# A change to a kernel

A Trainium2 kernel in Tile. Each change is traced through the code before it is run; then its result is given, and at the end why.

## The inputs

From the reference program:

~~~python
D_MODEL = 1024
BATCH = 1
SEQ = 512
DEPTH = 1
SSD_INNER = 2 * D_MODEL
SSD_HEAD_DIM = 64
SSD_HEADS = SSD_INNER // SSD_HEAD_DIM
SSD_GROUPS = 8
SSD_HEADS_PER_GROUP = SSD_HEADS // SSD_GROUPS
SSD_STATE = 128
SSD_CONV = 4
SSD_CHUNK = 128
SSD_CONV_DIM = SSD_INNER + 2 * SSD_GROUPS * SSD_STATE
SC_WIDTH = D_MODEL
SC_KERNEL = 3
N_EXPERTS = 64
TOP_K = 8
N_EXPERT_GROUPS = 8
TOPK_EXPERT_GROUPS = 4
D_EXPERT = 256
ROUTED_SCALE = 2.5
MOE_BLOCK = 128
LN_EPS = 1e-5
RMS_EPS = 1e-5
ALPHA = (2.0 * DEPTH) ** 0.25
BETA = (8.0 * DEPTH) ** -0.25
_IN_SIZES = (SSD_INNER, SSD_CONV_DIM, SSD_HEADS, SC_WIDTH, SC_WIDTH, SC_WIDTH, D_MODEL, D_MODEL)
IN_COLS = int(sum(_IN_SIZES))
IN_SPLITS = [int(v) for v in np.cumsum(_IN_SIZES)[:-1]]
DEPTH_2 = 2
N_MIXERS = 2
N_A = (DEPTH_2 + 1) // 2
N_B = DEPTH_2 // 2
A_HEADS = 16
A_QK_DIM = 64
A_V_DIM = 64
A_KV_RANK = 256
IDX_HEADS = 8
IDX_DIM = 64
TOPK_MAX = 256
A_IN = A_SPLITS[-1] + IDX_HEADS
B_HEADS = 8
B_HEAD_DIM = 64
def setup_inputs(seed=0):
    out = dict(first_inputs(seed))
    for name, value in second_inputs(seed + 1).items():
        if name != "x":
            out[name + "_2"] = value
    return out
def setup_inputs(seed=0):
    import zlib
    import numpy as np
    out = dict(_drawn_inputs(seed))
    spreads = {}
    factors = {'ssd_conv_b': 8.0,
     'ssd_D': 8.0,
     'ssd_norm_w': 3.74,
     'ada_b_2': 3.578,
     'a_kv_norm_2': 8.0,
     'b_subln_2': 8.0}
    for name, (base, spread) in spreads.items():
        noise = np.random.default_rng([zlib.crc32(name.encode()), seed]).standard_normal(out[name].shape)
        drawn = base * np.exp(spread * noise) if base else spread * noise
        out[name] = __import__('jax').numpy.asarray(drawn.astype(out[name].dtype))
    for name, factor in factors.items():
        out[name] = (out[name] * factor).astype(out[name].dtype)
    return out
~~~

## The kernel

This version passes the check below. Parts that the changes do not touch are left out, as marked.

~~~python
import math
from contextlib import ExitStack
from itertools import chain
import numpy as np
import concourse.bass as bass
import concourse.tile as tile
from concourse import mybir
F32 = mybir.dt.float32
F32R = mybir.dt.float32r
BF16 = mybir.dt.bfloat16
I32 = mybir.dt.int32
AF = mybir.ActivationFunctionType
# ... lines 13 to 15 left out
DRAM = bass.MemoryType.DRAM
D = 1024
NE = 64
T = 512
NT = 4
# ... lines 21 to 25 left out
LAM_INIT = 0.8 - 0.6 * math.exp(-0.3)
# ... lines 27 to 36 left out
def layout(x):
# ... lines 38 to 52 left out
    z, xs, B, C, dt, sb, sc, sh, ga, gb = np.split(
# ... lines 54 to 81 left out
    gu = np.concatenate([f("w_gate")[0], f("w_up")[0]], axis=2)
    o["w_gu"] = np.ascontiguousarray(
        gu.reshape(64, 2, 4, 128, 512).transpose(0, 1, 3, 2, 4)).reshape(64, 2, 128, 2048)
# ... lines 85 to 90 left out
    q, ckv, iq, ik, iw = np.split(w, [1024, 1280, 1792, 1856], axis=1)
# ... lines 92 to 118 left out
def body(tc, ins, out, stop=None, dump=None):
    nc = tc.nc
    top = ExitStack()
    V, S, G, PE = nc.vector, nc.scalar, nc.gpsimd, nc.tensor
    def pool(st, name, bufs=1, **kw):
        return st.enter_context(tc.tile_pool(name=name, bufs=bufs, reuse_waits="tile", **kw))
    def dpool(st, name):
        return st.enter_context(tc.tile_pool(name=name, bufs=1, space=DRAM))
    def dma(dst, src):
        return nc.sync.dma_start(dst, src)
    with top:
        cp = pool(top, "const")
        pp = pool(top, "psum", space=PSUM)
        dr = dpool(top, "scratch")
# ... lines 133 to 138 left out
        def nm(s):
            uid[0] += 1
            return f"{s}_{uid[0]}"
        def rsqrt(p, v, n, scale, eps):
            def tile(s, dt=F32, bufs=2):
                return p.tile([128, n], dt, name="rs_" + s, tag=f"rs_{s}{n}", bufs=bufs)
# ... lines 145 to 149 left out
            for _ in range(3):
# ... lines 151 to 161 left out
        def split(raw, hi, lo, eng=V):
            S.copy(hi, raw)
            eng.tensor_sub(lo, raw, hi.bitcast(F32))
        class W:
            def __init__(self, st, raw=3, hl=4, own=True, **kw):
                self.p = pool(st, "wts", **kw)
                self.rp = self.p if own is True else own.rp
                self.raw, self.hl = raw, hl
            def half(self, src, eng=V):
                r = self.rp.tile([128, 1024], F32, tag="raw", bufs=self.raw, name="raw")
                dma(r, src)
                hi = self.p.tile([128, 1024], F32R, tag="hi", bufs=self.hl, name="hi")
                lo = self.p.tile([128, 1024], F32R, tag="lo", bufs=self.hl, name="lo")
                split(r, hi, lo, eng)
                return hi, lo
            def get(self, src, n=KT, eng=V):
                out = [], []
                c = 2048 // n
                for a in range(2):
                    for t, o in zip(self.half(src[:, a * 1024:(a + 1) * 1024], eng), out):
                        for k in range(n // 2):
                            o.append(t[:, k * c:(k + 1) * c])
# ... lines 184 to 202 left out
        def lin_six(ws, act):
            ps = [psum() for _ in range(4)] + [psum("sm", 2) for _ in range(2)]
# ... lines 205 to 207 left out
        def bn(p, xt, st=None):
# ... lines 209 to 226 left out
        def ada_acc(p, w, j, cs, eng, bufs, n, q, ab=1):
            acc = p.tile([128, 512], F32, tag="ada_acc", bufs=ab, name="ada_acc")
            for hf in range(8 // n):
# ... lines 230 to 232 left out
                for k in range(n):
                    kk = hf * n + k
                    if eng is G:
# ... lines 236 to 239 left out
                    elif kk == 0:
                        eng.tensor_scalar(acc, r[:, k, :], cs[:, 0:1], None, op0=OP.mult)
                    else:
                        eng.scalar_tensor_tensor(acc, r[:, k, :], cs[:, kk:kk + 1], acc,
# ... lines 244 to 248 left out
        waiting = []
        def mod_sum(keep=0):
# ... lines 251 to 263 left out
            if name not in modd:
                modd[name] = dr.tile([1, 6 * D], F32, name=f"mod_{name}")
# ... lines 266 to 270 left out
        def mod_unit(p, name, w, brow, bcol, cs, plus, j, eng, n=1):
            mod_sum()
            waiting.append((p, ada_acc(p, w, j, cs, eng, 1 + 2 * n, n, G, n), name, brow, bcol, plus, j))
        class Ahead:
# ... lines 275 to 280 left out
            def step(self):
# ... lines 282 to 284 left out
                if now:
                    (name, _, brow, bcol, cs, plus, j), rs = now
                    acc = self.p.tile([128, 512], F32, tag="ada_acc", bufs=self.sums, name="ada_acc")
                for n in range(4):
                    if new:
                        tiles.append(self.load(new, n))
# ... lines 291 to 296 left out
                if now:
                    waiting.append((self.p, acc, name, brow, bcol, plus, j))
                self.now = (new, tiles) if new else None
        def mod(name, sec):
            return modd[name][:, sec * D:(sec + 1) * D]
        tok = cp.tile([128, 1 + NT], I32, name="tok")
        G.iota(tok[:, 0:1], pattern=[[0, 1]], base=T, channel_multiplier=1)
        G.iota(tok[:, 1:], pattern=[[128, NT]], base=0, channel_multiplier=1)
# ... lines 305 to 309 left out
        hst = top.enter_context(ExitStack())
# ... lines 311 to 315 left out
        wst = top.enter_context(ExitStack())
        w = W(wst, raw=3, hl=4)
        ssd = top.enter_context(ExitStack())
# ... lines 319 to 321 left out
        with ExitStack() as st:
            p = pool(st, "p0", side="right")
            E = mybir.EngineType
            st.enter_context(tc.manual_schedule(engines={E.DVE, E.Activation, E.Pool, E.PE}))
            x0 = []
            for i in range(NT):
                t = p.tile([128, D], F32, name=f"x{i}")
                dma(t, ins["x"][i * 128:(i + 1) * 128, :])
                x0.append(t)
            class Ada:
                def __init__(self, j):
                    self.j, self.raw, self.n = j, [], 0
                    for n in range(4):
                        self.raw.append(p.tile([128, 2, 512], F32, name="w_ada", bufs=8))
                        dma(self.raw[n], ins["w_ada"][j, n // 2][:, n % 2 * 2:n % 2 * 2 + 2, :])
                    self.sums = [p.tile([128, 512], F32, name="sum" + n, bufs=2) for n in "ab"]
                def part(self, n):
                    (a, b), r = self.sums, self.raw[n]
# ... lines 340 to 376 left out
            def turn_x(i):
                xn = p.tile([128, D], F32, name="xn0", bufs=2)
# ... lines 379 to 414 left out
            first_w = w.get(ins["w_in"][0], eng=G)
# ... lines 416 to 431 left out
            split(wdt, wdh, wdl)
        if stop == "h":
            return dump(locals())
        xp = pool(top, "xres", side="right")
        ma = [xp.tile([128, 2, T], F32, tag=f"x{k}", name=f"ma{k}") for k in range(NT)]
        ma = [ma[k // 2][:, k % 2, :] for k in range(KT)]
        with ssd as st:
# ... lines 439 to 452 left out
            with ExitStack() as s2:
# ... lines 454 to 482 left out
            split(dA, dAh, dAl)
# ... lines 484 to 492 left out
            ap_ = pool(st, "ada", side="right")
# ... lines 494 to 499 left out
            def conv_silu(ps, ti, dst):
# ... lines 501 to 505 left out
                th = sp.tile([128, T], F32, tag="cvt", bufs=2, name="cvt")
                S.activation(th, acc, AF.Tanh)
                V.scalar_tensor_tensor(dst, th, 1.0, acc, op0=OP.add, op1=OP.mult)
# ... lines 509 to 514 left out
            def project(g):
# ... lines 516 to 523 left out
                for a in range(2):
                    t = sp.tile([128, T], F32, tag=f"xs{a}", bufs=2, name=f"xs{a}")
                    conv_silu(lin_a(wx, a, hT), 2 * g + a, t)
                    r["x"].append(t)
                    yield
                wz = w.get(ins["w_in"][g * 3 + 2])
                Dr = r["D"] = sp.tile([128, 4], F32, tag="Dr", bufs=2, name="Dr")
# ... lines 531 to 543 left out
            def scan(g):
                r = group.pop(g)
                xs, BT, CT, Dr, gg = r["x"], r["B"], r["C"], r["D"], r["z"]
# ... lines 547 to 621 left out
                for a in range(2):
# ... lines 623 to 627 left out
                    hi = yp.tile([128, T], F32R, tag=f"ynh{kk % 8}", name="ynh")
                    lo = yp.tile([128, T], F32R, tag=f"ynl{kk % 8}", name="ynl")
                    S.activation(hi, ps, AF.Copy, scale=nrm[:, kk:kk + 1])
                    V.scalar_tensor_tensor(lo, ps, nrm[:, kk:kk + 1], hi.bitcast(F32),
                                           op0=OP.mult, op1=OP.subtract)
                    yn[0][kk], yn[1][kk] = hi, lo
            def output(half):
                act = [t[half * 8:half * 8 + 8] for t in yn]
                for mc in range(4):
                    tg, ps = [], []
                    if half:
                        wg = w.get(ins["w_in"][24 + 12 + mc])
                        for a in range(2):
# ... lines 641 to 643 left out
                            tg.append(t)
                            yield
                    wy = w.get(ins["w_ssd_out"][half * 4 + mc])
                    for a in range(2):
                        ps.append(lin_a(wy, a, act, 6, stop=False))
# ... lines 649 to 659 left out
            def run(gen, n=None):
                for _ in range(n or 1000):
# ... lines 662 to 664 left out
            def ada(eng):
                if len(units) > 12:
                    mod_unit(ap_, *units.pop(0), eng)
            run(project(0))
            for g in range(8):
# ... lines 670 to 672 left out
                for n, _ in enumerate(scan(g)):
# ... lines 674 to 677 left out
                for n, _ in enumerate(fill):
# ... lines 679 to 683 left out
        def row(p, tag, src, **kw):
            r = p.tile([128, D], F32, name=tag, tag=tag, **kw)
            load_row(r, src)
            return r
        h2d = dr.tile([T, D], F32, name="h2d")
        x1d = dr.tile([T, D], F32, name="x1d")
        Rd = dr.tile([T + 128, D], F32, name="Rd")
        Td = dr.tile([T * 64, 2], F32, name="Td")
        listst = top.enter_context(ExitStack())
        lists = pool(listst, "lists", side="right")
        mid = top.enter_context(ExitStack())
        mg = pool(mid, "merged", side="right")
        actT = ([mg.tile([128, T], F32R, name=f"ah{k}") for k in range(KT)],
                [mg.tile([128, T], F32R, name=f"al{k}") for k in range(KT)])
        adast = ExitStack()
        ap_ = pool(adast, "ada2", side="right")
        with ExitStack() as st:
# ... lines 701 to 715 left out
            pad = ap_.tile([128, 4, NE, 2], F32, name="pad")
            V.memset(pad, 0.0)
            V.tensor_copy(pad.bitcast(I32)[:, :, :, 0],
                          tok[:, 0:1][:, :, None].to_broadcast([128, 4, NE]))
# ... lines 720 to 735 left out
            order = ExitStack()
            E = mybir.EngineType
            order.enter_context(tc.manual_schedule(engines={E.DVE, E.Activation, E.Pool}))
            more = Ahead(ap_, units, 5)
            more.step()
            for ip in range(4):
                us = []
                for a in range(2):
# ... lines 744 to 756 left out
                    us.append(u)
# ... lines 758 to 761 left out
                for a in range(2):
# ... lines 763 to 765 left out
                    split(us[a], vh[i], vl[i])
            for mc in range(4):
                if mc == 3:
                    adast.close()
                    wxst = top.enter_context(ExitStack())
                    wx = W(wxst, hl=4, own=w, side="right")
                wg = next(ws)
                tg = []
                for a in range(2):
# ... lines 775 to 777 left out
                    tg.append(t)
# ... lines 779 to 792 left out
            order.close()
            first_w = [wx.get(ins["w_o"][c], n=2, eng=G) for c in range(2)]
        def token_tiles():
            return [xp.tile([128, D], F32, tag=f"x{i}", name=f"x{i}") for i in range(NT)]
        xt = token_tiles()
        for i, t in enumerate(xt):
# ... lines 799 to 801 left out
        def out_proj(src, act, i, cache, nk=KT, eng=V):
            while src is not None and len(cache) < 4:
                cache.append(w.get(src[len(cache)], n=2, eng=eng))
# ... lines 805 to 813 left out
        def residual(p, ps, i, g, alpha, acc=None):
            t = p.tile([128, D], F32, tag="rt", bufs=4, name="res")
# ... lines 816 to 820 left out
        def stats(p, src, st=None):
# ... lines 822 to 844 left out
        cnt = cp.tile([128, NE], I32, name="cnt")
# ... lines 846 to 848 left out
        with ExitStack() as st:
            p = pool(st, "o1")
            rw = p.tile([128, KT, NE], F32, tag="rt", bufs=4, name="rw")
            dma(rw, ins["router_w"])
            rwh = p.tile([128, KT, NE], F32R, name="rwh")
            rwl = p.tile([128, KT, NE], F32R, name="rwl")
            split(rw, rwh, rwl)
            rb = p.tile([128, NE], F32, name="rb")
            load_row(rb, ins["router_bias"])
            ei = p.tile([128, NE], F32, name="ei")
            G.iota(ei, pattern=[[1, NE]], base=1, channel_multiplier=0,
                   allow_small_or_imprecise_dtypes=True)
# ... lines 861 to 865 left out
            def small(name, shape=(128, NE), dt=F32, p=p, bufs=2):
                return p.tile(list(shape), dt, name=name, bufs=bufs)
            def logits(i):
                s = slice(i * 128, (i + 1) * 128)
                lg = psum("sm", 2)[:, :NE]
# ... lines 871 to 874 left out
            def choose(i, lg):
# ... lines 876 to 898 left out
                mr, sel, gate = small("mr", bufs=1), small("sel"), small("gate")
# ... lines 900 to 902 left out
                selb.append(p.tile([128, NE], BF16, name=f"selb{i}"))
                V.tensor_copy(selb[i], sel)
                gsum = small("gsum", (128, 1))
                V.tensor_tensor_reduce(gate, sg, sel, 1.0, 0.0, OP.mult, OP.add, gsum)
                V.reciprocal(gsum, gsum)
                return sel, gate, gsum
            def place(i, sel, gate, gsum):
                q = psum("sm", 2)[:, :NE]
# ... lines 911 to 916 left out
                r8, ix = small("r8", (128, 8)), small("ix", (128, 8), I32, lists, 4)
                V.max(r8, rk)
                V.tensor_scalar_add(ix, r8, -1.0)
                pl = small("pl", (128, 8, 2), F32, lists, 4)
                V.tensor_copy(pl.bitcast(I32)[:, :, 0], tok[:, i + 1:i + 2].to_broadcast([128, 8]))
                V.tensor_scalar(gate, gate, gsum, 2.5, op0=OP.mult, op1=OP.mult)
                for j in range(8):
                    jk = small("jk", bufs=1)
                    V.scalar_tensor_tensor(jk, rk, r8[:, j:j + 1], gate, op0=OP.is_equal,
                                           op1=OP.mult, accum_out=pl[:, j, 1:2])
                for j in range(8):
                    d = G.indirect_dma_start(
                        out=Td, out_offset=bass.IndirectOffsetOnAxis(ap=ix[:, j:j + 1], axis=0),
                        in_=pl[:, j, :], in_offset=None)
                    for o_ in sc:
                        tc.declare_no_dep(d.ins, o_.ins, reason="other rows")
                    sc.append(d)
            g1 = row(p, "g1", mod("m1", 2))
            l1g = row(p, "l1g", ins["ln1_g"])
            l1b = row(p, "l1b", ins["ln1_b"])
            s2 = row(p, "s2", mod("m1", 4))
            b2 = row(p, "b2", mod("m1", 3))
            cache = first_w
            def norms(i, ps):
                sm = p.tile([128, 2], F32, name="sm", bufs=2)
                t = residual(p, ps, i, g1, ALPHA, sm[:, 0:1])
                for src, a, b, dst in ((t, l1g, l1b, xt[i]), (xt[i], s2, b2, t)):
                    nb = p.tile([128, 3], F32, name="nb3", bufs=2)
                    V.tensor_scalar(nb[:, 0:1], sm[:, 0:1], -1.0 / D, None, op0=OP.mult)
                    S.activation(dst, src, AF.Square, bias=nb[:, 0:1], accum_out=nb[:, 1:2])
                    r = rsqrt(p, nb[:, 1:2], 1, 1.0 / D, LN_EPS)
                    if i < 2:
                        V.tensor_mul(nb[:, 2:3], nb[:, 0:1], r)
                        S.activation(t, src, AF.Identity, scale=r, bias=nb[:, 2:3])
                        G.tensor_mul(t, t, a)
                        r = 1.0
                    else:
                        V.scalar_tensor_tensor(t, src, nb[:, 0:1], a, op0=OP.add, op1=OP.mult)
                    V.scalar_tensor_tensor(dst, t, r, b, op0=OP.mult, op1=OP.add,
                                           accum_out=sm[:, 0:1])
                dma(h2d[i * 128:(i + 1) * 128, :], t)
                dma(x1d[i * 128:(i + 1) * 128, :], xt[i])
                return t
            with tc.manual_schedule(engines={mybir.EngineType.PE}):
                t, lg, ch = {}, {}, {}
                def product(i):
                    t[i] = norms(i, out_proj(ins["w_o"], actT, i, cache, eng=G))
                def after(i):
                    to_hT(p, t[i], i)
                    lg[i] = logits(i)
                    ch[i] = choose(i, lg[i])
                for i in range(3):
                    product(i)
                after(0)
                product(3)
                wsh = [w.get(ins[n][0], eng=G) for n in ("sh_gate", "sh_up")]
                place(0, *ch[0])
                after(1)
                psh = [psum() for _ in range(4)]
                lin_half(wsh, hT, 0, psh, (0,))
                place(1, *ch[1])
                lin_half(wsh, hT, 0, psh, (1,))
                after(2)
                lin_half(wsh, hT, 0, psh, (2,))
                place(2, *ch[2])
                lin_half(wsh, hT, 0, psh, (3,))
                after(3)
                lin_half(wsh, hT, 1, psh, (0,))
                place(3, *ch[3])
                lin_half(wsh, hT, 1, psh, (1, 2, 3))
            q = psum("sm", 2)[:, :NE]
            for j in range(NT):
                PE.matmul(q, one_b, selb[j], start=(j == 0), stop=(j == NT - 1))
            V.tensor_copy(cnt, q)
        wxst.close()
        mid.close()
        if stop == "x1":
            return dump(locals())
        moe = top.enter_context(ExitStack())
        mp = pool(moe, "moe", side="right")
# ... lines 997 to 1027 stand in the diff
                a_h = p.tile([128, T], F32R, name=f"sah{m}")
                a_l = p.tile([128, T], F32R, name=f"sal{m}")
                S.activation(a_h, th, AF.Copy, scale=0.5)
                V.scalar_tensor_tensor(a_l, th, 0.5, a_h.bitcast(F32), op0=OP.mult,
                                       op1=OP.subtract)
# ... lines 1033 to 1038 stand in the diff
                for n in range(2):
                    S.copy(y[:, n * 512:(n + 1) * 512], ps[n])
                dma(Rd[i * 128:(i + 1) * 128, :], y)
# ... lines 1042 to 1066 stand in the diff
                G.indirect_dma_start(out=buf[0:n, :], out_offset=None, in_=h2d,
                                     in_offset=index(b, e, n), bounds_check=T - 1,
                                     oob_is_err=False)
            def scatter(e, b, y, n=128):
                G.indirect_dma_start(out=Rd, out_offset=index(b, e, n), in_=y[0:n, :],
                                     in_offset=None, compute_op=OP.add)
            def rows(e):
                return G.value_load(cnt[0:1, e:e + 1], min_val=0, max_val=T)
            def fewest(e, f, *a):
                n = rows(e)
                def choose(lo, hi):
                    if hi - lo == 16:
                        return f(e, 0, *a, hi)
                    mid = (lo + hi) // 2
                    with tc.If(n > mid) as c:
                        choose(mid, hi)
                    with c.Else():
                        choose(lo, mid)
                choose(0, 128)
            def first_rows(e):
                fewest(e, gather, xg[e % 3])
            def more_rows(e):
                with tc.If(rows(e) > 128):
                    gather(e, 1, xg[3 + e % 2])
            class Rows:
                hi, lo = (p.tile([128, KT, 128], F32R, name=n) for n in ("xh", "xl"))
                def __init__(self, buf, banks):
                    self.buf, self.banks = buf, banks
                def turn(self):
                    for k in range(KT):
                        PE.transpose(self.banks[k // 4][:, k % 4 * 128:(k % 4 + 1) * 128],
                                     self.buf[:, k * 128:(k + 1) * 128], ident)
                def halves(self):
                    for kh, ps in enumerate(self.banks):
                        hi, lo = (t[:, kh * 4:kh * 4 + 4].rearrange("p k t -> p (k t)")
                                  for t in (self.hi, self.lo))
                        S.copy(hi, ps)
                        V.tensor_sub(lo, ps, hi.bitcast(F32))
            def gate_up(gu, x, ps):
# ... lines 1106 to 1111 stand in the diff
                a = ea[min(b, 1)]
                S.activation(a, ps[:, :256], AF.Tanh, scale=0.5)
                V.scalar_tensor_tensor(a, a, 1.0, ps[:, :256], op0=OP.add, op1=OP.mult)
                V.scalar_tensor_tensor(a, a, tt[:, b, e, 1:2], ps[:, 256:512], op0=OP.mult,
                                       op1=OP.mult)
                return a
            def act_t(a, pt):
                for z in range(2):
                    PE.transpose(pt[:, z * 128:(z + 1) * 128], a[:, z * 128:(z + 1) * 128], ident)
            def act_halves(pt):
                hi, lo = aT
                S.activation(hi, pt[:, :256], AF.Copy, scale=0.5)
                V.scalar_tensor_tensor(lo, pt[:, :256], 0.5, hi.bitcast(F32), op0=OP.mult,
                                       op1=OP.subtract)
            def down(w, pair):
                for n, ps in enumerate(pair):
                    c = slice(n * 512, (n + 1) * 512)
                    for z in range(2):
                        s = slice(z * 128, (z + 1) * 128)
                        mm3(ps, aT[0][:, s], aT[1][:, s], w[0][z][:, c], w[1][z][:, c], z == 0, z == 1)
            def down_out(pair, y):
                for n, ps in enumerate(pair):
                    S.copy(y[:, n * 512:(n + 1) * 512], ps)
            def rows_out(x="", n=1):
                return p.tile([128, D], F32, tag="ey" + x, bufs=n, name="ey")
            def more_blocks(e, x, y, b=2):
                x.turn()
                if b == 2:
                    with tc.If(rows(e) > 384):
                        gather(e, 3, x.buf)
                x.halves()
                gate_up(gu[e], x, bank_x)
                act(bank_x, e, b)
                act_t(ea[1], bank_y)
                act_halves(bank_y)
                down(dn[e], (bank_x, bank_y))
                down_out((bank_x, bank_y), y)
                scatter(e, b, y)
                if b == 2:
# ... lines 1151 to 1158 stand in the diff
                    more_rows(e)
            xT = Rows(xg[0], [psum("tr", 2) for _ in range(2)])
            xT.turn()
            xT.halves()
            E = mybir.EngineType
            bank_g, *pair, bank_x = (psum() for _ in range(4))
            bank_t, bank_y = (psum("sm", 2) for _ in range(2))
            for t in (*pair, bank_t, bank_y):
                V.memset(t, 0.0)
            y = None
            def count(e):
                return nc.values_load(cnt[0:1, e:e + 1], min_val=0, max_val=T,
                                      engines=[E.PE, E.Activation, E.DVE, E.Pool])
            def hint(e):
                if e < NE:
                    tc.mark_branch_hint_location(f"first{e}", counts[e] > 128, [E.PE])
            counts = {0: count(0)}
            hint(0)
            for e in range(NE + 2):
                if e == NE:
# ... lines 1179 to 1185 stand in the diff
                        dma(spare[4 + i // 2][:, i % 2 * D:(i % 2 + 1) * D],
                            x1d[i * 128:(i + 1) * 128, :])
                    g2, *lnr = spare[0][:, :D], spare[0][:, D:], spare[1][:, :D]
                    ts, x1 = ([spare[j + i // 2][:, i % 2 * D:(i % 2 + 1) * D] for i in range(NT)]
                              for j in (2, 4))
                    hot = spare[1][:, D:]
                if e < NE:
                    fetch(e + 1, 2)
                    fetch(e + 2, 0)
                    fetch(e + 2, 1)
                    n = counts[e]
                    if e + 1 < NE:
                        counts[e + 1] = count(e + 1)
                    gate_up(gu[e], xT, bank_g)
                if e + 3 < NE:
                    first_rows(e + 3)
                if 0 < e <= NE:
                    act_halves(bank_t)
# ... lines 1204 to 1210 stand in the diff
                        y = rows_out(n=2)
                        down_out(pair, y)
                        fewest(e - 2, scatter, y)
                    else:
                        for n, ps in enumerate(pair):
                            c = slice(n * 512, (n + 1) * 512)
                            V.tensor_mul(yl[e - NE][:, c], ps, g2[:, c])
                if e == NE:
                    down(dn[e - 1], pair)
                if e >= NE:
                    for i in range(e - NE, NT, 2):
                        V.tensor_mul(ts[i], ts[i], g2)
                        V.scalar_tensor_tensor(ts[i], x1[i], ALPHA, ts[i], op0=OP.mult, op1=OP.add)
                if e >= NE:
                    continue
                last = e == NE - 1
                if not last:
                    halve(e + 1, 0)
                    xT = Rows(xg[(e + 1) % 3], [psum("tr", 2) for _ in range(2)])
                    gu1 = [hl_tiles()]
                a = act(bank_g, e, 0)
                yx = rows_out("x")
                x = Rows(xg[3 + e % 2], (bank_x, bank_y))
                with tc.If(n > 128, label=f"first{e}") as c:
                    hint(e + 1)
                    x.turn()
                    with tc.If(rows(e) > 256):
                        gather(e, 2, x.buf)
                    x.halves()
                    if e:
                        down(dn[e - 1], pair)
                    gate_up(gu[e], x, bank_x)
                    if not last:
                        halve_to(gu1, e + 1, 1, 0)
                        xT.turn()
                    act(bank_x, e, 1)
                    if not last:
                        xT.halves()
                    act_t(a, bank_t)
                    act_t(ea[1], bank_y)
                    act_halves(bank_y)
                    down(dn[e], (bank_x, bank_y))
                    down_out((bank_x, bank_y), yx)
                    scatter(e, 1, yx)
                    with tc.If(n > 256):
                        more_blocks(e, x, yx)
                        if not last:
                            xT.halves()
                with c.Else():
                    hint(e + 1)
                    if not last:
                        xT.turn()
                        xT.halves()
                    if e:
                        down(dn[e - 1], pair)
                    act_t(a, bank_t)
                    if not last:
                        halve_to(gu1, e + 1, 1, 0)
                if not last:
                    gu1.append(hl_tiles())
                    halve_to(gu1, e + 1, 1, 1)
                    del raws[e + 1, 1]
                    add_halves(gu1, e + 1, 1)
                if last:
                    for j in range(2):
                        V.tensor_copy(toki[:, j:j + 1], tt.bitcast(I32)[:, 0, NE - 2 + j, 0:1])
                        V.tensor_scalar(hot[:, j * T:(j + 1) * T], tokrow, toki[:, j:j + 1], None,
# ... lines 1278 to 1283 stand in the diff
        hp = pool(hst, "hact2")
        hh_t = hp.tile([128, KT, T], F32R, name="hhi2")
        hl_t = hp.tile([128, KT, T], F32R, name="hlo2")
        hhi, hlo = ([t[:, k, :] for k in range(KT)] for t in (hh_t, hl_t))
        hT = (hhi, hlo)
        w = W(hst, raw=2, hl=8)
        def norm_rows(p, n, name=None, sc=0, sh=0, rows=None, tags=("lg", "lb"), **kw):
            if rows:
                lg, lb = rows
            else:
                lg = row(p, tags[0], ins["ln_g_2"][n:n + 1], **kw)
                lb = row(p, tags[1], ins["ln_b_2"][n:n + 1], **kw)
            if name is None:
                return lg, lb, None, None
            A, B = (hp.tile([128, KT], F32, name=nm("AB")) for _ in range(2))
            m = modc[name]
            G.tensor_mul(A, lnc[:, 0, n, :], m[:, sc * KT:(sc + 1) * KT])
            G.tensor_mul(B, lnc[:, 1, n, :], m[:, sc * KT:(sc + 1) * KT])
            G.tensor_add(B, B, m[:, sh * KT:(sh + 1) * KT])
            return lg, lb, A, B
        def finish(p, t, i, rows, bufs=4, st=None):
            lg, lb, A, B = rows
            xn = t
            if t is xt[i]:
                xn = p.tile([128, D], F32, name="xn", tag="rt", bufs=bufs)
            r, b = st or stats(p, t)
            if A is not None:
                S.activation(xn, t, AF.Identity, scale=r, bias=b)
                to_hT(p, xn, i, A, B)
                e = G if i < NT - 1 else V
                e.tensor_mul(xt[i], xn, lg)
                e.tensor_add(xt[i], xt[i], lb)
                return
            for n in range(2):
                c = slice(n * 512, (n + 1) * 512)
                S.activation(xn[:, c], t[:, c], AF.Identity, scale=r, bias=b)
                e = G if i < NT - 1 else V
                e.tensor_mul(xt[i][:, c], xn[:, c], lg[:, c])
                e.tensor_add(xt[i][:, c], xt[i][:, c], lb[:, c])
                dma(out[i * 128:(i + 1) * 128, c], xt[i][:, c])
        with ExitStack() as st:
            p = pool(st, "comb")
            rows = norm_rows(p, 4, "l0", 1, 0, lnr)
            xt = token_tiles()
            E = mybir.EngineType
            st.enter_context(tc.manual_schedule(engines={E.DVE, E.Activation, E.Pool, E.PE}))
            first_w = [w.get(ins["a_w_in"][0])]
            def total(i, ps):
                sb = p.tile([128, 2, 6], F32, name="bn_c", bufs=2)
                for n in range(2):
                    c = slice(n * 512, (n + 1) * 512)
                    for j in range(2):
                        PE.matmul(ps[n], hot[:, j * T + i * 128:j * T + (i + 1) * 128], yl[j][:, c],
                                  start=j == 0, stop=False)
                for n in range(2):
                    c = slice(n * 512, (n + 1) * 512)
                    PE.matmul(ps[n], ident, ts[i][:, c], start=False, stop=True)
                    V.bn_stats(sb[:, n, :], ps[n])
                return ps, stats(p, None, sb)
            def normed(i, ps, st):
                r, b = st
                for n in range(2):
                    S.activation(ts[i][:, n * 512:(n + 1) * 512], ps[n], AF.Identity, scale=r, bias=b)
                to_hT(p, ts[i], i, *rows[2:])
            def keep_x(i, e, j=None):
                if j is not None:
                    after = p.tile([128, 1], F32, name="after", bufs=3)
                    G.tensor_copy(after, hl_t[:, KT - 1, j * 128 + 127:j * 128 + 128].bitcast(F32))
                e.tensor_mul(xt[i], ts[i], rows[0])
                e.tensor_add(xt[i], xt[i], rows[1])
            ps = total(0, [psum("sm", 2) for _ in range(2)])
            ps1 = total(1, [psum() for _ in range(2)])
            normed(0, *ps)
            ps2 = total(2, [psum() for _ in range(2)])
            normed(1, *ps1)
            keep_x(0, G, 1)
            first = [psum() for _ in range(4)]
            ps = total(3, [psum("sm", 2) for _ in range(2)])
            lin_half(first_w, hT, 0, first, (0, 1))
            first_w.append(w.get(ins["a_w_in"][1]))
# ... lines 1364 to 1371 left out
        moe.close()
        listst.close()
# ... lines 1374 to 1395 left out
        def out_norm(w_src, l, sub, rows_src):
            with ExitStack() as st:
# ... lines 1398 to 1404 left out
        def attend(n, engines, *parts):
            with tc.manual_schedule(engines=engines):
                for u in range(2 * n + max(d for _, d in parts)):
# ... lines 1408 to 1422 left out
        with ExitStack() as att:
            with ExitStack() as st:
                for d in latest.values():
                    st.enter_context(tc.issue_after(d.ins))
# ... lines 1427 to 1432 left out
                with ExitStack() as s2:
# ... lines 1434 to 1469 left out
                    def columns():
                        for z in range(2):
# ... lines 1472 to 1479 left out
                            cT[0].append(h_)
                            cT[1].append(l_)
                        yield
                    def queries(cs):
                        for c in cs:
                            wc = w.get(ins["a_w_in"][3 + c], eng=V)
# ... lines 1486 to 1491 left out
                    def scores():
                        for i in range(1, NT):
# ... lines 1494 to 1511 left out
                            for _ in range(16):
# ... lines 1513 to 1519 left out
                    with tc.manual_schedule(engines={mybir.EngineType.PE}):
                        more = chain(latents(), queries([0, 1]), columns(), queries([2, 3]))
                        for _ in range(2):
                            next(more)
                        for _ in scores():
                            for _ in range(1):
                                next(more, None)
                        for _ in more:
                            pass
                    kT = [ap.tile([128, T], F32, tag=f"k{k}", name=f"k{k}") for k in range(KT)]
                    vv = [ap.tile([128, D], F32, tag=f"v{i}", name=f"v{i}") for i in range(NT)]
                    wk = w.get(ins["a_w_uk"][0], n=2, eng=G)
# ... lines 1532 to 1534 left out
                    wv = w.get(ins["a_w_uv"][0], n=2, eng=G)
# ... lines 1536 to 1577 left out
        def mlp(l, rows_src, units=()):
            with ExitStack() as st:
# ... lines 1580 to 1587 left out
                for qd in range(4):
                    for c in range(4):
# ... lines 1590 to 1592 left out
                        if qd == 0 and c < 3:
# ... lines 1594 to 1596 left out
                            todo = list(enumerate(lin_six(first, hT)))
                        else:
                            todo = [(c * 2 + a, None) for a in range(2)]
                        for k, ps in todo:
# ... lines 1601 to 1604 left out
                            split(r, f1[0][k], f1[1][k])
                    cache = []
                    for c in range(4):
                        cache.append(w.get(ins["mlp_w2"][l, qd * 4 + c], n=2))
# ... lines 1609 to 1613 left out
                    for i in range(NT):
# ... lines 1615 to 1617 left out
                        t = p.tile([128, D], F32, name="res", tag="rt", bufs=3)
# ... lines 1619 to 1633 left out
        with ExitStack() as att:
            with ExitStack() as st:
# ... lines 1636 to 1638 left out
                vv = [ap.tile([128, D], F32, name=f"v{i}") for i in range(NT)]
# ... lines 1640 to 1643 left out
                with ExitStack() as s2:
# ... lines 1645 to 1654 left out
                    def unit(j):
                        mod_sum(1)
                        name, wt, brow, bcol, cs, plus, _ = units[j]
                        waiting.append((q_, ada_acc(q_, wt, j, cs, V, 4, 1, G, 3), name, brow, bcol,
                                        plus, j))
                    todo = list(enumerate(lin_six([w.get(ins["b_w_in"][c]) for c in range(3)], hT)))
# ... lines 1661 to 1703 left out
                def exps(b, h):
# ... lines 1705 to 1708 left out
                    for i, c in both(b):
                        for m, P in enumerate(pq):
# ... lines 1711 to 1719 left out
                def outs(b, h):
                    PT, k = PTs.pop((b, h)), h % 4
                    if k == 0:
                        ots[b, h // 4] = ([bp.tile([128, 4, 128], F32, name="ot", bufs=4) for _ in range(2)],
                                          bp.tile([128, 2, 4], F32, name="ssq", bufs=2))
                    ot, ssq = ots[b, h // 4]
                    for a, (i, c) in enumerate(both(b)):
# ... lines 1727 to 1740 left out
                def out_turn(b, h):
                    if h % 4 == 3:
                        for a, (i, c) in enumerate(both(b)):
# ... lines 1744 to 1754 left out
def kernel(**inputs):
# ... lines 1756 to 1761 left out
    out = nc.dram_tensor("out_0", (T, D), F32, kind="ExternalOutput").ap()
# ... lines 1763 to 1765 left out
    return r.results[0]["out_0"].reshape(1, T, D)
~~~

## The check

Each version is built for the chip and then run in the instruction-level simulator with its race detector on. The run must end, and the outputs must be finite and agree with the reference within bounds. A version can fail by a data race, a semaphore race, a deadlock, NaN or inf, wrong values, a read of memory that it has not written, or a refusal by the build. The simulator fills memory that was never written with NaN and refuses most reads of bytes that still belong to an earlier tile. Tile gives a tile its slot at its first write; tiles of one tag take their slots in the order in which the code first writes them, while other ready work may be reordered; a deadlock over slots is found when the kernel is built.

## Change 1, to the kernel above

~~~diff
--- before.py
+++ after.py
@@ -997,31 +997,48 @@
         raws = {}
         ahead = []
         def fetch(e, a):
-            if e < NE:
+            if e < NE and (e, a) not in ahead:
                 ahead.append((e, a))
                 if len(ahead) > 2 and ahead[-3] in raws:
                     nc.sync.value_load(raws[ahead[-3]][0:1, 0:1].bitcast(I32))
-                r = raws[e, a] = mp.tile([128, 2048], F32, tag="raw", bufs=7, name="raw")
+                r = raws[e, a] = mp.tile([128, 2048], F32, tag="raw", bufs=8, name="raw")
                 dma(r, ins["w_dn"][e] if a == 2 else ins["w_gu"][e, a])
         tt = mp.tile([128, 4, NE, 2], F32, name="tt")
         xg = [*xt, mp.tile([128, D], F32, name="xg")]
         G.memset(xg[4], 0.0)
-        tokrow = mp.tile([128, T], F32, name="tokrow")
-        G.iota(tokrow, pattern=[[1, T]], base=0, channel_multiplier=0,
-               allow_small_or_imprecise_dtypes=True)
         toki = mp.tile([128, 2], F32, name="toki")
+        gst = top.enter_context(ExitStack())
+        gp = pool(gst, "gate", side="right")
+        gu, dn = {}, {}
+        def hl_tiles(a=1):
+            q, x, n = (ep, "", 8) if a else (gp, "a", 3)
+            return [q.tile([128, 1024], F32R, tag=t + x, bufs=n, name=t + x) for t in ("hi", "lo")]
+        def halve_to(ts, e, a, z, eng=V):
+            split(raws[e, a][:, z * 1024:(z + 1) * 1024], *ts[z], eng)
+        def add_halves(ts, e, a):
+            for z in ts:
+                for o, t in enumerate(z):
+                    if a < 2:
+                        gu.setdefault(e, ([], []))[o].extend([t[:, 0:512], t[:, 512:1024]])
+                    else:
+                        dn.setdefault(e, ([], []))[o].append(t)
+        def halve(e, a, engs=(V, V)):
+            ts = [hl_tiles(a), hl_tiles(a)]
+            for z in range(2):
+                halve_to(ts, e, a, z, engs[z])
+            add_halves(ts, e, a)
+            del raws[e, a]
         with ExitStack() as st:
             p = pool(st, "route")
-            for e in range(2):
-                for a in range(3):
-                    if (e, a) < (1, 2):
-                        fetch(e, a)
+            for n in range(8):
+                fetch(n // 3, n % 3)
             G.dma_start(tt.rearrange("p b e t -> p b (e t)"),
                         Td.rearrange("(b s e) t -> s b (e t)", b=4, s=128))
             sh = ([], [])
+            ths = p.tile([128, D], F32, name="shy", bufs=2)
             for m in range(2):
                 pg, pu = psh[m], psh[2 + m]
-                th = p.tile([128, T], F32, name=f"sth{m}")
+                th = ths[:, m * T:(m + 1) * T]
                 S.activation(th, pg, AF.Tanh, scale=0.5)
                 V.scalar_tensor_tensor(th, th, 1.0, pg, op0=OP.add, op1=OP.mult)
                 V.tensor_mul(th, pu, th)
@@ -1033,6 +1050,8 @@
                 sh[0].append(a_h)
                 sh[1].append(a_l)
             wsd = w.get(ins["sh_down"][0], n=2)
+            halve(0, 0)
+            fetch(2, 2)
             for i in range(NT):
                 ps = out_proj(None, sh, i, [wsd], nk=2)
                 y = p.tile([128, D], F32, name="shy", bufs=2)
@@ -1042,25 +1061,7 @@
         wst.close()
         hst.close()
         with ExitStack() as st:
-            p = pool(st, "exp")
-            gu, dn = {}, {}
-            def hl_tiles():
-                return [p.tile([128, 1024], F32R, tag=t, bufs=11, name=t) for t in ("hi", "lo")]
-            def halve_to(ts, e, a, z, eng=V):
-                split(raws[e, a][:, z * 1024:(z + 1) * 1024], *ts[z], eng)
-            def add_halves(ts, e, a):
-                for z in ts:
-                    for o, t in enumerate(z):
-                        if a < 2:
-                            gu.setdefault(e, ([], []))[o].extend([t[:, 0:512], t[:, 512:1024]])
-                        else:
-                            dn.setdefault(e, ([], []))[o].append(t)
-            def halve(e, a, engs=(V, V)):
-                ts = [hl_tiles(), hl_tiles()]
-                for z in range(2):
-                    halve_to(ts, e, a, z, engs[z])
-                add_halves(ts, e, a)
-                del raws[e, a]
+            p = ep = pool(st, "exp")
             def index(b, e, n):
                 return bass.IndirectOffsetOnAxis(ap=tt.bitcast(I32)[0:n, b, e, 0:1], axis=0)
             def gather(e, b, buf, n=128):
@@ -1106,6 +1107,9 @@
                 for k in range(KT):
                     mm3(ps, x.hi[:, k, :], x.lo[:, k, :], gu[0][k], gu[1][k], k == 0, k == KT - 1)
                 return ps
+            tokrow = p.tile([128, T], F32, name="tokrow")
+            G.iota(tokrow, pattern=[[1, T]], base=0, channel_multiplier=0,
+                   allow_small_or_imprecise_dtypes=True)
             ea = [p.tile([128, 256], F32, name=f"ea{b}") for b in range(2)]
             aT = [p.tile([128, 256], F32R, name=n) for n in ("ah", "al")]
             def act(ps, e, b):
@@ -1151,8 +1155,7 @@
                     with tc.If(n > 384):
                         more_blocks(e, x, y, 3)
             st.enter_context(tc.manual_schedule())
-            for a in range(2):
-                halve(0, a)
+            halve(0, 1)
             for e in range(3):
                 first_rows(e)
                 if e < 2:
@@ -1179,7 +1182,7 @@
                     for i in range(NT):
                         dma(ts[i], Rd[i * 128:(i + 1) * 128, :])
                 if e == NE - 1:
-                    spare = [mp.tile([128, 2048], F32, tag="raw", bufs=7, name="raw") for _ in range(6)]
+                    spare = [mp.tile([128, 2048], F32, tag="raw", bufs=8, name="raw") for _ in range(6)]
                     for j, src in enumerate((mod("m1", 5), ins["ln2_g"], ins["ln2_b"])):
                         load_row(spare[j // 2][:, j % 2 * D:(j % 2 + 1) * D], src)
                     for i in range(NT):
@@ -1204,7 +1207,7 @@
                 if e < NE:
                     halve(e, 2)
                 if e == NE:
-                    yl = mp.tile([128, 2048], F32, tag="raw", bufs=7, name="raw")
+                    yl = mp.tile([128, 2048], F32, tag="raw", bufs=8, name="raw")
                     yl = [yl[:, j * D:(j + 1) * D] for j in range(2)]
                 if e > 1:
                     if e < NE:
@@ -1278,6 +1281,7 @@
                                         op0=OP.is_equal)
                 if e + 2 < NE:
                     more_rows(e + 2)
+        gst.close()
         if stop == "ffn":
             return dump(locals())
         hst = top.enter_context(ExitStack())
~~~

### Trace

1. The diff, hunk by hunk.
 - `fetch`: skips a pair already in `ahead`; tag "raw" goes from 7 to 8 slots of 8192 bytes per partition.
 - `tokrow` and its iota move from `mp` to `p`/`ep` ("exp").
 - New right-side pool "gate" (`gst`, `gp`). `hl_tiles`, `halve_to`, `add_halves` and `halve` move up. Tiles of a == 0 go to `gp`, tags "hia"/"loa", 3 slots; all others go to `ep`, tags "hi"/"lo", 8 slots (formerly one pair of tags with 11).
 - Route: eight fetches replace five; the two `sth` tiles become halves of one "shy" tile; `halve(0, 0)` and `fetch(2, 2)` are added after `wsd`.
 - Exp: `p = ep = pool(st, "exp")`; `halve(0, 1)` replaces the loop over a.
 - `spare` and `yl`: 8 slots. `gst.close()` is added after the experts.

2. Fetch order. The range gives (0,0),(0,1),(0,2),(1,0),(1,1),(1,2),(2,0),(2,1): eight tiles in eight slots, then (2,2) after `halve(0, 0)` has read (0,0). At e=0 all three fetches are skipped by the guard. At e=1, `fetch(2, 2)` is skipped, then (3,0) and (3,1) come as tiles 9 and 10 and need (0,1) and (0,2), halved by `halve(0, 1)` and by `halve(e, 2)` at e=0. In general tile (e+2,1) has index 3e+7 and needs index 3e-1 = (e-1,2), halved one trip before. The slots suffice.

3. Does `value_load` of `ahead[-3]` miss or block? For (2,2) it is (2,0), still in `raws` and being loaded by an earlier DMA. For (e+1,2) in the steady state it is (e+1,0), which is halved later in that trip. Nothing it waits for lies behind it.

4. End of the raw ring. The fetches use 192 tiles. At e=63 `spare[0]`, `spare[1]`, `spare[4]` and `spare[5]` are written first; the earlier raws have been halved except (63,2), which is halved in the same trip. At e=64, `ts` writes `spare[2]` and `spare[3]`, then `yl` makes seven live tiles. Eight slots hold them.

5. Names and operands. Is `ep` read before it exists? `halve(0, 0)` calls `hl_tiles(0)`, and the conditional evaluates `(gp, "a", 3)` only, so `ep` is not touched in the route section. `halve(0, 1)` runs after `p = ep = pool(st, "exp")`. `tokrow` is written by its iota before the loop and read at e=63, inside the same `with`. Moving it changes no operand kind: the write is by GpSimd into SBUF.

6. `ths` is [128, 1024] and `th = ths[:, m * T:(m + 1) * T]` covers 0:512 and 512:1024, each written by the Tanh before it is read. The `y` tiles share tag "shy" with 2 slots; `ths` has its last read before the `y` loop, so its slot can return.

7. Pool nesting. On the right, "gate" lies over "moe"; `gst.close()` runs before `moe.close()`. The left "route" pool ends before `wst.close()` and `hst.close()`. Order holds. Space: raw grows by 8192 bytes, and 8 + 3 pairs equal the former 11 pairs; the whole total depends on pools left out, so it cannot be formed.

8. Slots of "hia"/"loa", by hand. In the route section `halve(0, 0)` writes two hi and two lo tiles for z=0 and z=1. `add_halves` puts them in `gu[0]` as entries k=0..3. Slots used: 2 of 3.

9. At e=0, `gate_up(gu[e], xT, bank_g)` reads all eight k entries. Then comes `halve(e + 1, 0)` with e+1 = 1: two more "hia" tiles. The z=0 tile takes the third slot. The z=1 tile is the fourth and needs one of `gu[0]`'s tiles released. Question: is the gate_up just issued the last reader of `gu[0]`?

10. It is not. Inside `with tc.If(n > 128, label=f"first{e}") as c:` stands `gate_up(gu[e], x, bank_x)`, and its body `mm3(ps, x.hi[:, k, :], x.lo[:, k, :], gu[0][k], gu[1][k], ...)` runs over `range(KT)`, so it reads entries 0..3. `more_blocks` reads `gu[e]` again. A tile's release depends on all its accessors, so both `gu[0]` tiles stay held until that If, which the code writes after `halve(e + 1, 0)`. Whether the branch would be taken at run time does not matter, since the instructions are traced.

11. Could the second half of `halve(1, 0)` be put after the If? `st.enter_context(tc.manual_schedule())` has no engine list and precedes the expert loop; elsewhere an explicit list names particular engines, and here the order written is held for all. The blocked write is `S.copy(hi, raw)` for z=1 on ScalarE. The If holds ScalarE and VectorE work too: `x.halves()`, `act(bank_x, e, 1)`. So the copy waits for the release, the release waits for the If's matmuls, and the If comes behind the copy. That is a cycle.

12. Cross-check against the old constant 11. Live at the peak in the branch: `gu[e]` 4, `dn[e-1]` 2, `dn[e]` 2, (e+1,0) 2, and z=0 of (e+1,1) 1, total 11. Split by a, the a == 0 share is 2 + 2 = 4 and the rest is 2 + 2 + 2 + 1 = 7. The new division is 3 and 8: the sum is the same, one slot too few on the gate side and one to spare on the other. The spare slot cannot help, since these tags do not share slots.

13. The "hi" side: at e=0 there are `gu[0]` a=1 (2), `dn[0]` (2), z=0 of (1,1); a middle trip has 7, and z=1 of (e+1,1) follows the If, when `gu[e]` and `dn[e-1]` are free. Eight suffices.

14. Weighing. The raw ring, the names, the pool nesting and the "shy" reuse close. The "hia"/"loa" tags need four slots at every trip but the last and have three, from e=0 on, independent of timing or data. The builder is expected to find the slot cycle at `halve(1, 0)`, before any simulation. A space refusal could only come from sums that are not visible. The forecast is a deadlock.

Verdict before the run: it deadlocks (chance of passing: 6 in 100).

### Result

The version deadlocked.

~~~text
DeadlockException: Deadlock detected!
Tile hia_9035 (needed by I-9039, InstTensorCopy from kernel.py::163) is waiting for a slot of tag 'hia' (without tag= or offset=, a tile's tag is its name) of pool 'gate' (bufs=3); all of that tag's slots are held by hia_8654, hia_8656, hia_9033.
Tile raw_9722 (needed by I-9723, InstDMACopy from kernel.py::128) is waiting for a slot of tag 'raw' (without tag= or offset=, a tile's tag is its name) of pool 'moe' (bufs=8); all of that tag's slots are held by raw_8608, raw_8612, raw_8616, raw_8620, raw_8624, raw_8664, raw_9319, raw_9323.
If the tiles on a line above must be live at the same time, raise bufs= for their tag or give some of them another tag.
  line 1767, in kernel: with tile.TileContext(nc) as tc:
~~~

## Trying a fix

Steps 9 to 12 found it: hia_8654 and hia_8656 are (0,0), hia_9033 the first half of (1,0); I-9039 wants a fourth of bufs=3. raw_9722, fetch (3,2), needs unfinished (1,0). Moving odd experts' gates to ep avoids enlarging "gate" in the route section.

~~~diff
--- before.py
+++ after.py
@@ -1012,5 +1012,5 @@
         gu, dn = {}, {}
         def hl_tiles(a=1):
-            q, x, n = (ep, "", 8) if a else (gp, "a", 3)
+            q, x, n = (ep, "", 9) if a else (gp, "a", 2)
             return [q.tile([128, 1024], F32R, tag=t + x, bufs=n, name=t + x) for t in ("hi", "lo")]
         def halve_to(ts, e, a, z, eng=V):
@@ -1024,5 +1024,5 @@
                         dn.setdefault(e, ([], []))[o].append(t)
         def halve(e, a, engs=(V, V)):
-            ts = [hl_tiles(a), hl_tiles(a)]
+            ts = [hl_tiles(a or e % 2), hl_tiles(a or e % 2)]
             for z in range(2):
                 halve_to(ts, e, a, z, engs[z])
~~~

Gate tiles of even experts alone need two slots: (e+2,0) is written after the If of expert e. The ep side peaks at two a == 0 tiles, two of gu[e] a == 1, four down tiles and one of (e+1,1), nine in all. The sum stays 11 pairs, and the route section holds one pair fewer. The raw line should vanish with the copy. What remains is a space refusal from pools not shown, or a later fault that the deadlock hid. Chance of passing: 82 in 100.

The patched version passed the check.

The pass confirms that the "hia"/"loa" slots were the fault and that nine "hi"/"lo" slots suffice. It cures the fault without added order, keeping `halve(0, 0)` in the route section and eight "raw" slots. What it gives up is the division by a alone: odd experts' gate tiles share "hi"/"lo". That enlarging "gate" would not fit was not tested. The patched version was not run on a chip.

## Why change 1 failed

The rule that decides the case is Tile's: a tile holds its slot until all its accessors are done, and, without `offset=`, a slot of one tag cannot serve another. Before the change, one pair of tags had 11 slots each, as many as the tiles live at the peak, so any free slot served whichever half came next.

On a chip. The build stops while the instructions are being ordered, so no program exists and nothing reaches a chip.

The trace in hindsight. Steps 9 and 10 decided it, and both hold: the fourth "hia" tile is written while `gu[0]` still has a reader inside the later If. The result bears out step 11, which inferred from the bare `manual_schedule()` call that the copy cannot go behind the If. Step 13's eight slots for "hi" belong to the division by a; the patched version needs nine there, because odd experts' gate tiles join them. Step 7 left the space total open; the pass shows that the patched version fits. The pass also bears out the raw count of step 2.

To carry over. When one tag's slots are divided among two tags, recount the peak of live tiles for each new tag separately, counting later readers inside an If, since a matching sum (3 + 8 = 11) does not let a spare slot in one tag serve the other.
